# A change to a kernel

A Trainium2 kernel in raw Bass. Each change is traced through the code before it is run; then its result is given, and at the end why.

## The inputs

From the reference program:

~~~python
D_MODEL = 1024
BATCH = 1
SEQ = 256
DEPTH = 2
N_MIXERS = 2
HEAD_DIM = 64
N_HEADS = D_MODEL // HEAD_DIM
N_RWKV = (DEPTH + 1) // 2
N_MOBA = DEPTH // 2
DECAY_LORA = max(32, int(round(1.8 * D_MODEL ** 0.5 / 32)) * 32)
AAA_LORA = max(32, int(round(1.8 * D_MODEL ** 0.5 / 32)) * 32)
GATE_LORA = max(32, int(round(0.6 * D_MODEL ** 0.8 / 32)) * 32)
GN_EPS = HEAD_DIM * 1e-5
MOBA_BLOCK = 256
MOBA_TOPK = 3
Q_CHUNK = 128
ROPE_THETA = 10000.0
D_FF = -(-8 * D_MODEL // (3 * 256)) * 256
ALPHA = (2 * DEPTH) ** 0.25
BETA = (8 * DEPTH) ** -0.25
LN_EPS = 1e-5
DEPTH_2 = 1
N_MEM = 256
D_MIX = D_MODEL
ML_HEADS = 4
ML_DH = D_MIX // 2 // ML_HEADS
ML_W = ML_HEADS * ML_DH
ML_CHUNK = 64
CONV_W = 4
FX_HEADS = 8
FX_DH = (D_MIX - ML_W) // FX_HEADS
FX_W = FX_HEADS * FX_DH
Q_BLOCK = 128
X_HEADS = 4
X_DH = D_MODEL // X_HEADS
D_FF_2 = 4 * D_MODEL
EPS = 1e-6
IN_SIZES = (2 * ML_W, ML_W, ML_W, ML_HEADS, ML_HEADS, FX_W, FX_W, FX_W, FX_HEADS)
def setup_inputs(seed=0):
    out = dict(first_inputs(seed))
    for name, value in second_inputs(seed + 1).items():
        if name != "x":
            out[name + "_2"] = value
    return out
def setup_inputs(seed=0):
    import zlib
    import numpy as np
    out = dict(_drawn_inputs(seed))
    spreads = {}
    factors = {'rwkv_w1': 7.351,
     'rwkv_w2': 7.217,
     'rwkv_a0': 5.047,
     'rwkv_k_k': 7.266,
     'rwkv_k_a': 4.284,
     'rwkv_gn_g': 4.895,
     'rwkv_gn_b': 7.794,
     'ml_conv_b_2': 8.0,
     'ml_b_i_2': 64.0,
     'ml_b_f_2': 31.176,
     'fx_b_f_2': 26.648,
     'ln_x_2': 5.053,
     'ln_mem_2': 3.577}
    for name, (base, spread) in spreads.items():
        noise = np.random.default_rng([zlib.crc32(name.encode()), seed]).standard_normal(out[name].shape)
        drawn = base * np.exp(spread * noise) if base else spread * noise
        out[name] = __import__('jax').numpy.asarray(drawn.astype(out[name].dtype))
    for name, factor in factors.items():
        out[name] = (out[name] * factor).astype(out[name].dtype)
    return out
~~~

## The kernel

This version passes the check below. Parts that the changes do not touch are left out, as marked.

~~~python
from contextlib import ExitStack
import numpy as np
import concourse.bass as bass
from concourse import mybir
F32 = mybir.dt.float32
F32R = mybir.dt.float32r
ALU = mybir.AluOpType
ACT = mybir.ActivationFunctionType
AX_X = mybir.AxisListType.X
P = 128
T = 256
TT = T // P
C = 1024
KT = C // P
HD = 64
NEG = -1.0e30
SLAB = 2048
RAW = 3
WS = 3
# ... lines 20 to 25 left out
GLORA = 160
# ... lines 27 to 104 left out
PARAMS = [("rwkv_mu", 6 * KT), ("rwkv_w0", KT), ("rwkv_a0", KT), ("rwkv_k_k", KT), ("rwkv_k_a", KT),
# ... lines 106 to 108 left out
PCOL = {}
for _name, _n in PARAMS:
    PCOL[_name] = sum(n for _, n in PARAMS[:len(PCOL)])
N_PARAMS = sum(n for _, n in PARAMS)
# ... lines 113 to 119 left out
    at, out = 0, {}
# ... lines 121 to 129 left out
def build(nc, d, out, upto=99):
    plan, first = weight_plan()
    n_slabs = len(plan)
    with ExitStack() as ctx:
        def sb(name, shape, dt=F32, where=None):
            return (where or ctx).enter_context(nc.sbuf_tensor(name, shape, dt))
        def sem(name):
            return ctx.enter_context(nc.semaphore(name))
        ps = ctx.enter_context(nc.psum_tensor("ps", [P, 8, 512], F32))
        w_raw = sb("w_raw", [P, RAW, SLAB])
        w_hi = sb("w_hi", [P, WS, SLAB], F32R)
        w_lo = sb("w_lo", [P, WS, SLAB], F32R)
        x_tm = sb("x_tm", [P, TT, C])
        mix_hi = sb("mix_hi", [P, KT, T], F32R)
        mix_lo = sb("mix_lo", [P, KT, T], F32R)
        cols_b, n_b = const_columns("base")
        base_c = sb("base_c", [P, n_b])
        par = sb("par", [P, N_PARAMS])
# ... lines 148 to 157 left out
        ident = base_c[:, 0:P]
        causal = base_c[:, P:4 * P]
        with ExitStack() as a_rw:
# ... lines 161 to 164 left out
            v_tm = sb("v_tm", [P, TT, C], where=a_rw)
            cols_r, n_r = const_columns("rwkv")
            rw_c = sb("rw_c", [P, n_r], where=a_rw)
            lora_wa = sb("lora_wa", [2 * LORA, T], where=a_rw)
            sw, av, kk = (sb(n, [P, 16, P], where=a_rw) for n in ("sw", "av", "kk"))
            sig_g = sb("sig_g", [P, T], where=a_rw)
            sig_g2 = sb("sig_g2", [GLORA - P, T], where=a_rw)
            with ExitStack() as a:
# ... lines 173 to 179 stand in the diff
            a1 = v_tm[:, 0, KT * LORA:2 * KT * LORA].rearrange("p (k n) -> p k n", k=KT)
            g1 = x_tm[:, :, :].rearrange("p t c -> p (t c)")[:, 0:KT * GLORA].rearrange("p (k n) -> p k n", k=KT)
            with ExitStack() as a:
                dd_m = [sb(f"dd_{n}", [P, TT, 2, 4, HB], where=a) for n in ("a", "b")]
                nt_m, w_m = (sb(n, [P, TT, 4, HB], where=a) for n in ("nt_m", "w_m"))
                off_m = [sb(f"off_{n}", [HB, TT, 4, HB], where=a) for n in ("a", "b")]
                rb = sb("rb", [P, 2, TT, 4, P], where=a)
                akrk_b = sb("akrk_b", [P, TT, 4, 2, P], where=a)
# ... lines 188 to 203 left out
            g_sb, y_sq, y_fm, y_sb = (w_raw[:, 1, 512 * n:512 * n + 512].rearrange("p (a b) -> p a b", a=m)
# ... lines 205 to 211 left out
        def rc(name, lo=0, n=None):
            at, m = cols_r[name]
            return rw_c[:, at + lo:at + (n or m)]
# ... lines 215 to 264 left out
        raw_loaded = [sem(f"raw_loaded{i}") for i in range(RAW)]
        hi_done, lo_done, slab_done = sem("hi_done"), sem("lo_done"), sem("slab_done")
        dve_step, act_step, pool_step = sem("dve_step"), sem("act_step"), sem("pool_step")
        consts_loaded, par_loaded, x_loaded, xt_loaded = (
            sem("consts_loaded"), sem("par_loaded"), sem("x_loaded"), [sem("xt_loaded0"), sem("xt_loaded1")])
        lora1_loaded, lora2_loaded = sem("lora1_loaded"), sem("lora2_loaded")
        out_stored = sem("out_stored")
        eps_set = sem("eps_set")
        def wait_slab(eng, i, r=0, per=0):
            eng.wait_ge(lo_done, i + 1 + r * per)
        def wview(w, i, kind):
            v = w[:, i % WS, :]
# ... lines 277 to 283 stand in the diff
        chain_ready, chain_taken = sem("chain_ready"), sem("chain_taken")
        side_ready, side_act, side_dve = sem("side_ready"), sem("side_act"), sem("side_dve")
        kk2_ready, rkr_ready, cum_ready, exp_done, prep_ready, growth_done, k_scale_ready = (
            sem(n) for n in ("kk2_ready", "rkr_ready", "cum_ready", "exp_done", "prep_ready", "growth_done", "k_scale_ready",))
        inv_ready = [sem(f"inv_ready{t}") for t in range(TT)]
        inv_taken = [sem(f"inv_taken{t}") for t in range(TT)]
        near_taken = [sem(f"near_taken{t}") for t in range(TT)]
        turned_taken = [sem(f"turned_taken{t}") for t in range(TT)]
        yvar_ready, ysd_ready, y_ready, rwkv_lo_done = (
            sem(n) for n in ("yvar_ready", "ysd_ready", "y_ready", "rwkv_lo_done"))
        rate_ready, rate_taken, norm_ready, norm_taken = (
            sem(n) for n in ("rate_ready", "rate_taken", "norm_ready", "norm_taken"))
        bonus_ready, gn_loaded, one_less_set = sem("bonus_ready"), sem("gn_loaded"), sem("one_less_set")
        gate_lora_loaded, kmod_ready, kk_ready, a_ready, ymean_ready, ysq_ready = (
            sem(n) for n in ("gate_lora_loaded", "kmod_ready", "kk_ready", "a_ready", "ymean_ready",
# ... lines 299 to 340 left out
        MIXES = [("r", 0), ("k", 2), ("w", 1), ("a", 4), ("v", 3), ("g", 5)]
        stat_ready, sd_ready, xn_ready, tr_ready, xfm_ready, xhi_ready, xlo_ready, xtm_ready = (
            sem(n) for n in ("stat_ready", "sd_ready", "xn_ready", "tr_ready", "xfm_ready", "xhi_ready",
                             "xlo_ready", "xtm_ready"))
        gain_loaded = sem("gain_loaded")
        ffn_act, ffn_taken, hid_hi_done, hid_ready = (
            sem(n) for n in ("ffn_act", "ffn_taken", "hid_hi_done", "hid_ready"))
        p_taken = sem("p_taken")
        late_loaded = sem("late_loaded")
        rot_ready, rope_done, scores_ready, masked_ready, exp_ready, p_ready, pt_ready, pt_taken = (
            sem(n) for n in ("rot_ready", "rope_done", "scores_ready", "masked_ready", "exp_ready", "p_ready",
                             "pt_ready", "pt_taken"))
        o_ready, o_taken, o_lo_done = sem("o_ready"), sem("o_taken"), sem("o_lo_done")
        conv_ready, silu_ready, gate_mm, gate_abs, gate_ln, gate_rows, gate_tr, gate_cols, em_ready = (
            sem(n) for n in ("conv_ready", "silu_ready", "gate_mm", "gate_abs", "gate_ln", "gate_rows", "gate_tr",
                             "gate_cols", "em_ready"))
        row_ready, row_taken, w_ready, ml_var, ml_sd, ml_ready, ml_tr, ml_fm = (
            sem(n) for n in ("row_ready", "row_taken", "w_ready", "ml_var", "ml_sd", "ml_ready", "ml_tr", "ml_fm"))
        bank_done = sem("bank_done")
        rstd_ready, xn0_ready, xn_act, xn_dve = sem("rstd_ready"), sem("xn0_ready"), sem("xn_act"), sem("xn_dve")
        mem_loaded, final_ready = sem("mem_loaded"), sem("final_ready")
# ... lines 362 to 399 left out
        def pcol(name, n=0):
            return par[:, PCOL[name] + n:PCOL[name] + n + 1]
        def chain(eng, s):
            count = [0]
            def link(ins):
                count[0] += 1
                ins.then_inc(s, 1)
                eng.wait_ge(s, count[0])
# ... lines 408 to 410 left out
        def _(sp):
            def load_g(g):
                at = slice(256 * g, 256 * g + 256)
                for dst, src in ((g2, d["g2"][0:P]), (g2b, d["g2"][P:GLORA])):
                    sp.dma_start(dst[:, :], src[:, at]).then_inc(gate_lora_loaded, 16)
                if g:
                    sp.wait_ge(y_ready, g)
                for dst, src in ((gn_g, d["gn_g"]), (gn_b, d["gn_b"])):
                    sp.dma_start(dst[:, :], src[:, at].partition_broadcast(P)).then_inc(gn_loaded, 16)
# ... lines 420 to 431 stand in the diff
                    sp.wait_ge(mix_lo_done, 4)
                    load_g(0)
            for g in range(1, 4):
                if g == 3:
                    sp.wait_ge(chain_ready, chain_at(2, C_Y1) + 1)
                    sp.dma_start(x_tm[:, :, :], d["x"]).then_inc(x_loaded, 16)
                sp.wait_ge(side_ready, side_at(g - 1, S_G) + 1)
                load_g(g)
                if g == 1:
                    load(17)
            sp.wait_ge(rwkv_lo_done, 3)
            load(16)
            rounds = (n_slabs - 18) // 6
            with sp.Fori(0, rounds) as r:
# ... lines 446 to 449 left out
            for n, (t, at) in enumerate(((0, slice(0, C)), (1, slice(0, 512)), (1, slice(512, C)))):
                sp.wait_ge(final_ready, n + 1)
                sp.dma_start(out[:, t, at], xn[:, t, at]).then_inc(out_stored, 16)
            sp.wait_ge(out_stored, 48)
        @block.scalar
        def _(act):
            link = chain(act, act_step)
            def hi(i, r=0, per=0):
                if i >= n_slabs:
                    return
                act.wait_ge(raw_loaded[i % RAW], 16 * (i // RAW + 1) + r * (16 * per // RAW))
                if i >= WS:
                    act.wait_ge(slab_done, i - WS + 1 + r * per)
                nc.scalar.copy(w_hi[:, i % WS, :], w_raw[:, i % RAW, :]).then_inc(hi_done, 1)
            def take_proj(i):
                act.wait_ge(slab_done, i + 1)
                n, g = i // 4, i % 4
                if n == 2:
                    nc.scalar.copy(v_tm[:, :, 256 * g:256 * g + 256],
                                   ps[:, v_bank(i), :].rearrange("p (a b) -> p a b", a=2)).then_inc(proj_taken, 1)
                else:
                    dst = (r_fm, k_fm)[n]
                    nc.scalar.copy(dst[:, 4 * g:4 * g + 4, :],
                                   ps[:, i % 4, :].rearrange("p (a b) -> p a b", a=4)).then_inc(proj_taken, 1)
                if i < 9:
                    hi(i + WS)
# ... lines 476 to 499 stand in the diff
            def chain_bank(g, k):
                n = chain_at(g, k)
                act.wait_ge(chain_ready, n + 1)
                return ps[:, n % 2, :]
            def side(g, k):
                n = side_at(g, k)
                act.wait_ge(side_ready, n + 1)
                return ps[:, side_bank(n), :]
            def squares(g):
                act.wait_ge(mixed_ready, 7)
                act.wait_ge(proj_taken, 5 + g)
                for m in range(2):
                    at = slice(4 * g + 2 * m, 4 * g + 2 * m + 2)
                    ins = nc.scalar.activation(k_squared[:, at, :], k_fm[:, at, :], ACT.Square,
                                               scale=pcol("rwkv_k_k", 2 * g + m))
                ins.then_inc(kk2_ready, 1)
            def key_scale(g):
# ... lines 517 to 520 left out
                for m in range(2):
                    ins = nc.scalar.activation(kmod[:, 2 * m:2 * m + 2, :], av[:, 4 * g + 2 * m:4 * g + 2 * m + 2, :], ACT.Identity,
                                               scale=pcol("rwkv_k_a", 2 * g + m),
                                               bias=one_less_ka[:, 2 * g + m:2 * g + m + 1])
                ins.then_inc(k_scale_ready, 1)
            def growth(g):
# ... lines 527 to 530 left out
                nc.scalar.activation(mid_plus[:, :], cum[:, :, P // 2 - 1], ACT.Copy, scale=DECAY)
                link(nc.scalar.activation(mid_minus[:, :], cum[:, :, P // 2 - 1], ACT.Copy, scale=-DECAY))
# ... lines 533 to 547 left out
            def hi_half(i, q):
                act.wait_ge(raw_loaded[i % RAW], 16 * (i // RAW + 1))
                act.wait_ge(slab_done, i - WS + 1)
                at = slice(1024 * q, 1024 * q + 1024)
                ins = nc.scalar.copy(w_hi[:, i % WS, at], w_raw[:, i % RAW, at])
                if q:
                    ins.then_inc(hi_done, 1)
            def take_rates(g):
                for q, (name, dst) in enumerate((("rwkv_w0", sw), ("rwkv_a0", av))):
                    act.wait_ge(rate_ready, 2 * g + q + 1)
                    z = ps[:, RATE_BANKS[g][q], :]
                    for m in range(2):
                        ins = nc.scalar.activation(dst[:, 4 * g + 2 * m:4 * g + 2 * m + 2, :], z[:, T * m:T * m + T].rearrange(
                            "p (t c) -> p t c", t=2), ACT.Sigmoid, bias=pcol(name, 2 * g + m))
# ... lines 562 to 566 left out
            def side_step(g, k):
                z = side(g, k)
                if k == S_BON:
                    ins = nc.scalar.copy(bon[:, g, :], z[:, 0:8])
                elif k == S_BK:
                    ins = nc.scalar.copy(bk_tm[:, :, :, :].rearrange("p a b c -> p (a b c)"), z)
                elif k == S_G:
                    if g == 0:
                        act.wait_ge(lo_done, 14)
                    ins = nc.scalar.copy((g_sb if g < 3 else g_last)[:, :, :], z.rearrange("p (a b) -> p a b", a=2))
                else:
# ... lines 578 to 581 left out
                    nc.scalar.copy((y_fm if g < 3 else y_last_fm)[:, :, f], z)
                    ins = nc.scalar.copy(mix_hi[:, 2 * g:2 * g + 2, f], z)
                ins.then_inc(side_act, 1)
            def chain_step(g, k):
                z = chain_bank(g, k)
                low, high = slice(0, HB), slice(HB, P)
                if k in (C_U0, C_U1):
                    ins = nc.scalar.copy(u_m[low, :], z[low, 0:256])
                elif k in (C_V0, C_V1):
                    ins = nc.scalar.copy(u_m[high, :], z[high, 0:256])
                elif k in (C_SA0, C_SA1):
                    ins = nc.scalar.copy(sa_m[low, k == C_SA1, :], z[low, 0:256])
                elif k in (C_SB0, C_SB1):
                    ins = nc.scalar.copy(sa_m[high, k == C_SB1, :], z[high, 0:256])
                elif k == C_ST:
                    for m in range(2):
                        ins = nc.scalar.activation(state[:, m, :], z[:, HD * m:HD * m + HD], ACT.Copy,
                                                   scale=sdec[:, g, m:m + 1])
                else:
                    t = int(k == C_Y1)
                    ins = nc.scalar.copy((y_sb if g < 3 else y_last)[:, 4 * t:4 * t + 4, :], z[:, 0:256].rearrange("p (h c) -> p h c", h=4))
                ins.then_inc(chain_taken, 1)
            def take_near(g):
                n = side_at(g, S_NT)
                act.wait_ge(side_ready, n + 1)
                nc.scalar.copy(nt_m[:, :, :, :].rearrange("p t h c -> p (t h c)"), ps[:, side_bank(n), :]).then_inc(side_act, 1)
            def take_turned(g, slot, t):
                act.wait_ge(inv_taken[t], SLOTS * g + slot + 1)
                nc.scalar.copy(by_bank(dd_m[g % 2][:, t, 1]), level_banks(t, 1)).then_inc(turned_taken[t], 1)
# ... lines 611 to 618 left out
            act.wait_ge(lora1_mm, 2)
# ... lines 620 to 625 left out
            take_proj(5)
            decay(0)
            squares(1)
            take_proj(6)
            squares(2)
            take_norm(1)
            take_proj(7)
            take_norm(2)
            squares(3)
            take_proj(8)
            take_norm(3)
            take_near(0)
            take_proj(9)
            for g in range(4):
                for slot in range(SLOTS):
# ... lines 641 to 650 left out
                    if g < 3:
                        if slot == 0:
                            key_scale(g + 1)
                        elif slot == 1:
                            growth(g + 1)
                        elif slot == 3:
                            decay(g + 1)
                        elif slot == NEAR_SLOT:
                            take_near(g + 1)
                    if (g, slot) == (0, 7):
                        take_proj(10)
                    elif (g, slot) == (0, 9):
                        take_proj(11)
# ... lines 664 to 666 left out
            for k in LAST_CHAIN:
                chain_step(3, k)
                if k == C_ST:
                    hi(first["rwkv_o"] + WS)
                elif k == C_U1:
                    last_deviation(0)
                elif k == C_SA1:
                    side_step(3, S_G)
                elif k == C_V1:
                    side_step(2, S_YT)
            side_step(3, S_YT)
            hi(first["rwkv_o"] + 1 + WS)
            last_deviation(1)
            side_step(3, S_YU)
            def after(i, r=0, per=0):
                hi(i + WS, r, per)
# ... lines 683 to 702 left out
            def normalized(q, t, src):
# ... lines 704 to 708 left out
                else:
                    ins = nc.scalar.activation(xn[:, t, at], src[:, t, at], ACT.Copy, scale=rstd[:, t:t + 1])
                ins.then_inc(xn_act if t else xn0_ready, 1)
            def to_features(q, k):
                name, g_at, b_at, e, mean = NORMS[q]
                act.wait_ge(tr_ready, KT * FM_NORMS.index(q) + 2 * (k // 2) + 2)
                if q not in BY_PARTS and q != 5:
                    return nc.scalar.activation(x_hi[:, k, :], feature_tile(q, k), ACT.Copy, scale=pcol(g_at[0], g_at[1] + k))
                if b_at:
                    return nc.scalar.activation(x_fm[:, k, :], feature_tile(q, k), ACT.Identity,
                                                scale=pcol(g_at[0], g_at[1] + k), bias=pcol(b_at[0], b_at[1] + k))
                return nc.scalar.activation(x_fm[:, k, :], feature_tile(q, k), ACT.Copy, scale=pcol(g_at[0], g_at[1] + k))
            def high_part(k, n):
                nc.scalar.copy(x_hi[:, k:k + n, :], x_fm[:, k:k + n, :]).then_inc(xhi_ready, n)
# ... lines 723 to 775 left out
            def ffn(name):
                s0, n, h0, per, rounds = FFN[name]
                slabs = per * (2 if name == "ff2" else 3)
                def step(j, r=0):
                    up, down = ffn_slabs(name, j)
                    if j < n:
# ... lines 782 to 793 left out
                        nc.scalar.copy(hid_hi[:, j % 2, :], hid[:, j % 2, :]).then_inc(hid_hi_done, 1)
# ... lines 795 to 807 left out
            def take(n, i, dst, scale=1.0):
                act.wait_ge(slab_done, i + 1)
                nc.scalar.activation(dst, ps[:, n % 3, :].rearrange("p (a b) -> p a b", a=2), ACT.Copy,
# ... lines 811 to 819 left out
            def take_pt(u, dst, n):
                act.wait_ge(pt_ready, u + 1)
                nc.scalar.copy(dst[:, u % 4, 0:n], ps[:, 4 + u % 4, 0:n]).then_inc(pt_taken, 1)
            def take_o(o, bank, o_sb, f2, ready=None):
# ... lines 824 to 826 left out
                z = ps[:, bank, :].rearrange("p (a b) -> p a b", a=2)
                nc.scalar.copy(o_sb[:, :, :], z)
                nc.scalar.copy(mix_hi[:, f2, :], z).then_inc(o_taken, 1)
            load_gain("mix", 0, 0)
# ... lines 831 to 867 left out
            load_gain("mix", 1, 2)
# ... lines 869 to 889 left out
            nc.scalar.copy(tc[:, :, :], ps[:, 3, 0:P].rearrange("p (a b) -> p a b", a=2)).then_inc(gate_cols, 1)
# ... lines 891 to 907 left out
            def take_memory(n):
# ... lines 909 to 912 left out
                nc.scalar.copy(dst, z).then_inc(p_taken, 1)
# ... lines 914 to 934 left out
            for b in range(2):
                act.wait_ge(ml_fm, b + 1)
                nc.scalar.copy(mix_hi[:, 2 * b:2 * b + 2, :], se_o[:, :, :]).then_inc(o_taken, 1)
# ... lines 938 to 965 left out
        def _(pool):
# ... lines 967 to 979 left out
            def outputs(g):
# ... lines 981 to 983 left out
                plink(tt(y_sb[:, :, :], y_sb[:, :, :], along(ymean[:, :], HD), ALU.subtract))
                tt(y_sq[:, :, :], y_sb[:, :, :], y_sb[:, :, :], ALU.mult).then_inc(ysq_ready, 1)
                pool.wait_ge(yvar_ready, g + 1)
                plink(nc.gpsimd.tensor_scalar(yrs[:, :], yvar[:, :], 1.0 / HD, GN_EPS, ALU.mult, ALU.add))
# ... lines 988 to 995 left out
                plink(tt(flat(y_sb), flat(y_sb), over(gn_b[:, :], TT), ALU.add))
                plink(tt(flat(y_sb), flat(y_sb), flat(y_sq), ALU.add))
# ... lines 998 to 1015 left out
            plink(tt(offset, offset, over(gn_b[:, :], TT), ALU.add))
# ... lines 1017 to 1019 left out
            def gain_offset(q, t, n):
                at = slice(512 * n, 512 * n + 512)
                plink(nc.gpsimd.tensor_tensor(x_tm[:, t, at], xn[:, t, at], gain[:, 0, at], ALU.mult))
                ins = nc.gpsimd.tensor_tensor(x_tm[:, t, at], x_tm[:, t, at], gain[:, 1, at], ALU.add)
# ... lines 1024 to 1036 left out
        def _(dve):
            link = chain(dve, dve_step)
            V = nc.vector
            for n, e in enumerate((LN_EPS, GN_EPS, RMS_EPS)):
                ins = V.memset(eps_c[:, n:n + 1], e)
            link(ins)
            def lo(i, r=0, per=0):
                if i >= n_slabs:
                    return
                dve.wait_ge(hi_done, i + 1 + r * per)
# ... lines 1047 to 1083 stand in the diff
            mix(5)
            lo(7)
            dve.wait_ge(slab_done, 4)
            mix_low(2, 4, mix_lo, mix_hi)
            dve.wait_ge(consts_loaded, 32)
            dve.wait_ge(par_loaded, 16)
            V.tensor_scalar(one_less_ka[:, :], par[:, PCOL["rwkv_k_a"]:PCOL["rwkv_k_a"] + KT], -1.0, 1.0, ALU.mult, ALU.add)\
             .then_inc(one_less_set, 1)
            for k in range(KT):
                ins = V.tensor_scalar(rk_sel[:, k, :], rc("headsel"), pcol("rwkv_r_k", k), None, ALU.mult)
            link(ins)
            flat = lambda t: t.rearrange("p a b -> p (a b)")
            def decays(g):
# ... lines 1097 to 1100 left out
                else:
                    dve.wait_ge(mix_lo_done, 4)
                V.tensor_tensor_scan(flat(cum), rc("reset"), flat(sw[:, k4, :]), 0.0, ALU.mult, ALU.add).then_inc(cum_ready, 1)
# ... lines 1104 to 1106 left out
            def normalized_k(g, m):
# ... lines 1108 to 1111 left out
                V.scalar_tensor_tensor(kk[:, at, :], k_fm[:, at, :], pcol("rwkv_k_k", 2 * g + m), norm_k[:, at, :],
# ... lines 1113 to 1121 left out
            def y_mean(g):
                dve.wait_ge(chain_taken, chain_at(g, C_Y1) + 1)
                link(V.tensor_reduce(ymean[:, :], y_sb[:, :, :], AX_X, ALU.add))
                V.tensor_scalar(ymean[:, :], ymean[:, :], 1.0 / HD, None, ALU.mult).then_inc(ymean_ready, 1)
            def y_variance(g):
                dve.wait_ge(ysq_ready, g + 1)
                V.tensor_reduce(yvar[:, :], y_sq[:, :, :], AX_X, ALU.add).then_inc(yvar_ready, 1)
            def mix_out_low(g, k=S_YT):
                wait_side(dve, side_at(g, k))
                f = slice(0, T) if g < 3 else tok(int(k == S_YU))
                V.tensor_tensor(mix_lo[:, 2 * g:2 * g + 2, f], (y_fm if g < 3 else y_last_fm)[:, :, f], mix_hi[:, 2 * g:2 * g + 2, f].bitcast(F32),
                                ALU.subtract).then_inc(rwkv_lo_done, 1)
            def last_statistics(t):
# ... lines 1135 to 1137 left out
                link(V.tensor_reduce(mean, y, AX_X, ALU.add))
                link(V.scalar_tensor_tensor(y, along(mean, HD), -1.0 / HD, y, ALU.mult, ALU.add))
                link(V.tensor_tensor(y2, y, y, ALU.mult))
                V.tensor_reduce(last_var[:, at], y2, AX_X, ALU.add).then_inc(yvar_ready, 1)
            def last_outputs(t):
# ... lines 1143 to 1150 left out
                V.tensor_tensor(flat2, flat2, e_pos[:, 2 * t:2 * t + 2, :].rearrange("p a c -> p (a c)"), ALU.add)\
                 .then_inc(y_ready, 1)
            def take_scores(g):
# ... lines 1154 to 1159 left out
                for t in range(TT):
                    four = dd[:, t, 0, :, :]
                    V.tensor_tensor(four, four, over(rc("ident_h"), 4), ALU.add).then_inc(near_taken[t], 1)
# ... lines 1163 to 1176 left out
            def take_half_level(g, slot):
                n, dd = slot // 2 + 1, dd_m[g % 2]
                for t in range(TT):
# ... lines 1180 to 1183 left out
                    else:
                        d = by_bank(dd[:, t, 0])
                        V.tensor_tensor(d, level_banks(t, 0), d, ALU.add).then_inc(inv_taken[t], 1)
            def lo_quarter(i, q):
                at = slice(512 * q, 512 * q + 512)
                dve.wait_ge(hi_done, i + 1)
                ins = V.tensor_tensor(w_lo[:, i % WS, at], w_raw[:, i % RAW, at], w_hi[:, i % WS, at].bitcast(F32), ALU.subtract)
                if q == 3:
                    ins.then_inc(lo_done, 1)
# ... lines 1193 to 1196 left out
            lo(8)
            a_tilde(0)
            lo(9)
            for m in range(2):
                normalized_k(1, m)
            lo(10)
# ... lines 1203 to 1205 left out
            for g in range(4):
                for slot in range(SLOTS):
# ... lines 1208 to 1214 left out
                    elif (g, slot) == (1, 6):
# ... lines 1216 to 1221 left out
                    if g < 3:
                        if slot == 0:
                            decays(g + 1)
                        elif slot == 1:
                            modified_k(g + 1)
                        elif slot == 4:
                            a_tilde(g + 1)
                    if g:
                        if slot == 6:
                            y_mean(g - 1)
                        elif slot == 8:
                            y_variance(g - 1)
            lo(first["rwkv_o"] + WS)
# ... lines 1235 to 1240 left out
            lo(first["rwkv_o"] + 1 + WS)
            mix_out_low(3, S_YU)
            def after(i, r=0, per=0):
                lo(i + WS, r, per)
            def add_product(src, scale, t, n, last_slab, product, base=0):
# ... lines 1246 to 1250 left out
                return V.scalar_tensor_tensor(at, at, scale, ps[:, base + 2 * t + n, :], ALU.mult, ALU.add)
# ... lines 1252 to 1263 left out
            def normalized(q, t, at, src):
                dve.wait_ge(rstd_ready, 2 * q + t + 1)
                if NORMS[q][4]:
                    ins = V.tensor_scalar(xn[:, t, at], src[:, t, at], mv[:, t, 0:1], rstd[:, t:t + 1],
                                          ALU.subtract, ALU.mult)
# ... lines 1269 to 1271 left out
            def to_features(q, k):
                name, g_at, b_at, e, mean = NORMS[q]
                dve.wait_ge(tr_ready, KT * FM_NORMS.index(q) + 2 * (k // 2) + 2)
                if b_at:
                    return V.tensor_scalar(x_fm[:, k, :], feature_tile(q, k), pcol(g_at[0], g_at[1] + k),
                                           pcol(b_at[0], b_at[1] + k), ALU.mult, ALU.add)
                return V.tensor_scalar(x_fm[:, k, :], feature_tile(q, k), pcol(g_at[0], g_at[1] + k), None, ALU.mult)
            def low_part(q, k, n, ready):
                dve.wait_ge(xhi_ready, KT * FM_NORMS.index(q) + ready)
                V.tensor_tensor(x_lo[:, k:k + n, :], x_fm[:, k:k + n, :], x_hi[:, k:k + n, :].bitcast(F32), ALU.subtract)\
                 .then_inc(xlo_ready, n)
            def features(q):
                if q not in BY_PARTS:
                    g_at = NORMS[q][1]
                    for k in range(KT):
                        dve.wait_ge(xhi_ready, KT * FM_NORMS.index(q) + 2 * (k // 2) + 2)
                        V.scalar_tensor_tensor(x_lo[:, k, :], feature_tile(q, k), pcol(g_at[0], g_at[1] + k),
                                               x_hi[:, k, :].bitcast(F32), ALU.mult, ALU.subtract).then_inc(xlo_ready, 1)
# ... lines 1290 to 1325 left out
            def last_of_first_model(scale, last_slab, product):
                def centred(t, at):
                    return V.scalar_tensor_tensor(x_tm[:, t, at], x_tm[:, t, at], mv[:, t, 0:1], gain[:, 0, at],
                                                  ALU.subtract, ALU.mult)
                def scaled(t, at):
                    dve.wait_ge(rstd_ready, 6 + t + 1)
                    V.scalar_tensor_tensor(x_tm[:, t, at], x_tm[:, t, at], rstd[:, t:t + 1], gain[:, 1, at],
                                           ALU.mult, ALU.add).then_inc(stat_ready, 1)
# ... lines 1334 to 1365 left out
            def ffn(name):
                s0, n, h0, per, rounds = FFN[name]
                slabs = per * (2 if name == "ff2" else 3)
                def step(j, r=0):
                    up, down = ffn_slabs(name, j)
                    if j < n:
# ... lines 1372 to 1389 left out
                        V.tensor_tensor(hid_lo[:, j % 2, :], hid[:, j % 2, :], hid_hi[:, j % 2, :].bitcast(F32),
                                        ALU.subtract).then_inc(hid_ready, 1)
# ... lines 1392 to 1403 left out
            def masked(u, s, tiles, mask):
                dve.wait_ge(scores_ready, u + 1)
                for t, c0, c1 in tiles:
                    n = 2 * (u % 4) + t
                    ins = V.tensor_tensor_reduce(out=s[:, u % 4, c0:c1], in0=ps[:, 4 + u % 4, c0:c1], in1=mask(u, t, c0, c1),
                                                 scale=1.0, scalar=-3.0e38, op0=ALU.add, op1=ALU.max,
# ... lines 1410 to 1420 left out
            def out_low(o, o_sb, f2):
                dve.wait_ge(o_taken, o + 1)
                V.tensor_tensor(mix_lo[:, f2, :], o_sb[:, :, :], mix_hi[:, f2, :].bitcast(F32),
                                ALU.subtract).then_inc(o_lo_done, 1)
# ... lines 1425 to 1437 left out
            def rope(g, n):
# ... lines 1439 to 1444 left out
                V.tensor_tensor(dst[:, :, :], dst[:, :, :], rt[:, :, :], ALU.add).then_inc(rope_done, 1)
# ... lines 1446 to 1483 left out
            link(V.tensor_scalar(zf[:, :], ps[0:12, 3, 0:T], gate_bf[:, :], None, ALU.add))
            link(V.tensor_scalar(gi[0:4, :], ps[0:4, 3, T:2 * T], gate_bi[:, :], None, ALU.add))
# ... lines 1486 to 1488 left out
            link(V.tensor_tensor(zf[:, :], zf[:, :], za[:, :], ALU.subtract))
            link(V.tensor_tensor_scan(gst[0:12, :], ones_t[:, :], zf[:, :], 0.0, ALU.mult, ALU.add))
            link(V.tensor_tensor(gi[0:4, :], gi[0:4, :], gst[0:4, :], ALU.subtract))
# ... lines 1492 to 1500 left out
            for k in range(KT):
                ins = V.tensor_scalar(conv_out[:, k, :], conv_in[:, k, 0:T], pcol("ml_conv_w_2", k), pcol("ml_conv_b_2", k),
                                      ALU.mult, ALU.add)
            link(ins)
            for n in range(1, 4):
# ... lines 1506 to 1508 left out
                for k in range(KT):
                    ins = V.scalar_tensor_tensor(conv_out[:, k, :], conv_in[:, k, n:n + T], pcol("ml_conv_w_2", KT * n + k),
                                                 conv_out[:, k, :], ALU.mult, ALU.add)
# ... lines 1512 to 1519 left out
            for t in range(TT):
                ins = V.tensor_tensor(em[:, 4 * t:4 * t + 4], tc[:, t, 0:4], tc[:, t, 32:36], ALU.add)
            ins.then_inc(em_ready, 1)
            def rows(u, n):
                dve.wait_ge(row_ready, n + 1)
                for t, c0, c1 in CAUSAL:
                    z = ps[:, 3, 0:c1 - c0]
                    dst = bias[:, u, c0:c1]
                    if n < 4:
                        ins = V.scalar_tensor_tensor(dst, z, tc[:, t, 32 + n:33 + n], causal[:, c0:c1], ALU.subtract, ALU.add)
                    else:
                        link(V.tensor_scalar(dst, z, -1.0, tc[:, t, n:n + 1], ALU.mult, ALU.add))
                        ins = V.tensor_tensor(dst, dst, causal[:, c0:c1], ALU.add)
# ... lines 1533 to 1553 left out
            for u in range(4):
                dve.wait_ge(scores_ready, U_ML + u + 1)
                dve.wait_ge(w_ready, u + 1)
                for t, c0, c1 in CAUSAL:
                    ins = V.tensor_tensor_reduce(out=se_s[:, u, c0:c1], in0=ps[:, 4 + u, c0:c1], in1=bias[:, u, c0:c1],
                                                 scale=1.0, scalar=0.0, op0=ALU.mult, op1=ALU.add,
# ... lines 1560 to 1580 left out
            V.tensor_reduce(ml_rs[:, :], ml_sq, AX_X, ALU.add).then_inc(ml_var, 1)
# ... lines 1582 to 1591 left out
            for b in range(2):
                dve.wait_ge(ml_tr, b + 1)
                dve.wait_ge(o_lo_done, O_FX + 1 + b)
                for m in range(2):
                    ins = V.tensor_scalar(se_o[:, m, :], ps[:, b, T * m:T * m + T], pcol("ml_norm_2", 2 * b + m), None, ALU.mult)
# ... lines 1597 to 1628 left out
        def _(pe):
            def three(out, hi_l, lo_l, hi_r, lo_r, start, stop):
                nc.tensor.matmul(out, hi_l, hi_r, start=start, stop=False)
                nc.tensor.matmul(out, hi_l, lo_r, start=False, stop=False)
                return nc.tensor.matmul(out, lo_l, hi_r, start=False, stop=stop)
            def wide_fm(i, hi_x, lo_x, bank, r=0, per=0):
                wait_slab(pe, i, r, per)
                wh, wl = wview(w_hi, i, "wide"), wview(w_lo, i, "wide")
                for m in range(2):
                    for k in range(KT):
                        f = slice(P * m, P * m + P)
# ... lines 1640 to 1649 stand in the diff
                        last = three(ps[:, bank, T * m:T * m + T], wh[:, k, f], wl[:, k, f], hi_x[:, k, :], lo_x[:, k, :],
                                     n == 0 and m == 0, n == KT - 1 and m == 1)
                last.then_inc(slab_done, 1)
            def wide_tm(i, hi_x, lo_x, bank):
                wait_slab(pe, i)
                wh, wl = wview(w_hi, i, "wide"), wview(w_lo, i, "wide")
                for t in range(TT):
                    for k in range(KT):
                        f = slice(P * t, P * t + P)
                        last = three(ps[:, bank, T * t:T * t + T], hi_x[:, k, f], lo_x[:, k, f], wh[:, k, :], wl[:, k, :],
                                     k == 0, k == KT - 1)
                last.then_inc(slab_done, 1)
            def tall_unit(i, hi_x, lo_x, start, stop, t, n, base=0):
                wh, wl = wview(w_hi, i, "tall"), wview(w_lo, i, "tall")
                for k in range(2):
                    f, c = slice(P * t, P * t + P), slice(512 * n, 512 * n + 512)
                    last = three(ps[:, base + 2 * t + n, :], hi_x[:, k, f], lo_x[:, k, f], wh[:, k, c], wl[:, k, c],
# ... lines 1667 to 1669 left out
                elif stop:
                    last.then_inc(bank_done, 1)
            def tall(i, hi_x, lo_x, start, r=0, per=0):
                wait_slab(pe, i, r, per)
                for t in range(TT):
                    for n in range(2):
                        tall_unit(i, hi_x, lo_x, start, False, t, n)
            mm = nc.tensor.matmul
            fence = chain(pe, pe_step)
            for i in range(4):
# ... lines 1680 to 1688 stand in the diff
            last.then_inc(lora1_mm, 1)
            def chain_bank(g, k):
                n = chain_at(g, k)
                if n >= 2:
                    pe.wait_ge(chain_taken, n - 1)
                return ps[:, n % 2, :]
            def free_side(n):
                if n >= 2:
# ... lines 1697 to 1702 left out
            def side_step(g, k):
# ... lines 1704 to 1712 left out
                elif k == S_BK:
# ... lines 1714 to 1717 left out
                elif k == S_G:
# ... lines 1719 to 1722 left out
                elif k in PAIRS:
# ... lines 1724 to 1782 left out
            def chain_step(g, k):
# ... lines 1784 to 1797 left out
                elif k in (C_SA0, C_SA1, C_SB0, C_SB1):
                    half = halves_of(int(k in (C_SB0, C_SB1)))
                    pe.wait_ge(chain_taken, chain_at(g, k))
                    pe.wait_ge(inv_taken[t], SLOTS * (g + 1))
                    for s, h in enumerate(HEADS):
                        last = mm(z[half, HD * h:HD * h + HD], dd[half, t, 0, s, :], u_m[half, HD * h:HD * h + HD],
                                  start=True, stop=True)
                elif k in (C_V0, C_V1):
# ... lines 1806 to 1809 left out
                elif k == C_ST:
# ... lines 1811 to 1830 left out
            pe.wait_ge(mix_lo_done, 3)
            for i in range(4, 8):
                pe.wait_ge(proj_taken, i - 3)
                if i == 6:
                    pe.wait_ge(rate_taken, 8)
                wide_fm(i, rx_hi, rx_lo, i % 4)
                if i == 4:
                    pe.wait_ge(lora1_out, 1)
                    pe.wait_ge(lora2_loaded, 32)
                    pe.wait_ge(consts_loaded, 32)
                    decay_and_rate(0)
                    pe.wait_ge(proj_taken, 4)
                    decay_and_rate(1)
# ... lines 1844 to 1849 stand in the diff
                                      start=k == 0, stop=k == KT - 1)
                    last.then_inc(lora1_mm, 1)
                    pe.wait_ge(rate_taken, 2)
                    key_norm(0)
                    pe.wait_ge(rate_taken, 4)
                    decay_and_rate(3)
                elif i == 7:
                    key_norm(1)
                    key_norm(2)
            pe.wait_ge(mix_lo_done, 4)
            pe.wait_ge(proj_taken, 7)
            wide_tm(8, mix_hi, mix_lo, v_bank(8))
# ... lines 1862 to 1866 left out
            wide_tm(9, mix_hi, mix_lo, v_bank(9))
            pe.wait_ge(norm_taken, 4)
            pe.wait_ge(proj_taken, 10)
            def v_part(n):
# ... lines 1871 to 1873 left out
                wh, wl = wview(w_hi, i, "wide"), wview(w_lo, i, "wide")
                last = three(ps[:, v_bank(i), T * t:T * t + T], mix_hi[:, k, tok(t)], mix_lo[:, k, tok(t)], wh[:, k, :], wl[:, k, :],
# ... lines 1876 to 1917 left out
            def out_unit(i, t, n):
                wait_slab(pe, first["rwkv_o"] + i)
                wh, wl = wview(w_hi, first["rwkv_o"] + i, "tall"), wview(w_lo, first["rwkv_o"] + i, "tall")
                f, c = tok(t), slice(512 * n, 512 * n + 512)
                for k in range(2):
                    last = three(ps[:, 2 + 2 * t + n, :], mix_hi[:, 2 * i + k, f], mix_lo[:, 2 * i + k, f], wh[:, k, c], wl[:, k, c],
# ... lines 1924 to 1926 left out
                elif i == 3:
# ... lines 1928 to 1979 left out
            def product(section, count):
                pe.wait_ge(o_taken, count)
                part = lambda i: (mix_hi[:, 2 * i:2 * i + 2, :], mix_lo[:, 2 * i:2 * i + 2, :])
# ... lines 1983 to 1988 left out
            def ffn(name, q):
                s0, n, h0, per, rounds = FFN[name]
                slabs = per * (2 if name == "ff2" else 3)
                def step(j, r=0):
                    up, down = ffn_slabs(name, j)
                    if j < n:
                        if h0 + j >= 2:
                            pe.wait_ge(ffn_taken, h0 + j - 1 + r * per)
                        for m, i in enumerate(up):
                            if j == 0 and m == 0:
                                wide_as_ready(i, x_hi, x_lo, 4, k_order(q), xlo_ready)
# ... lines 2000 to 2017 left out
            def project(n, i, wide, order=None):
                if n >= 3:
                    pe.wait_ge(p_taken, max(n - 2, P_FIRST["x_q"]) if n >= P_FIRST["x_q"] else n - 2)
                if order:
                    wide_as_ready(i, x_hi, x_lo, n % 3, order, xlo_ready)
# ... lines 2023 to 2059 left out
            def moba_outputs(g):
                bank = 3 if g < 3 else 4
                if g < 3:
                    pe.wait_ge(rope_done, 2 * g + 4)
                for s, h in enumerate(HEADS):
# ... lines 2065 to 2067 left out
                    mm(ps[q, bank, T * m:T * m + T], v(0), ma_p[:, s, 0:T], start=True, stop=False)
                    last = mm(ps[q, bank, T * m + P:T * m + T], v(1), ma_p[:, s, T:T + P], start=False, stop=True)
                last.then_inc(o_ready, 1)
            def moba_unit(i, t, n):
                tall_unit(first["moba_o"] + i, mix_hi[:, 2 * i:2 * i + 2, :], mix_lo[:, 2 * i:2 * i + 2, :], i == 0, i == 3, t, n)
# ... lines 2073 to 2132 left out
            def memory_product(n):
                pe.wait_ge(p_taken, MEMORY_TAKEN[n])
                if n == 0:
                    wide_as_ready(memory_slab(0), x_hi, x_lo, MEMORY_BANK[0],
# ... lines 2137 to 2226 left out
            def mixed_unit(i, t, n):
                tall_unit(first["mix_o"] + i, mix_hi[:, 2 * i:2 * i + 2, :], mix_lo[:, 2 * i:2 * i + 2, :], i == 0, i == 3, t, n)
# ... lines 2229 to 2298 left out
    for which, names in CONST_SETS.items():
# ... lines 2300 to 2312 left out
~~~

## The check

Each version is built for the chip and then run in the instruction-level simulator with its race detector on. The run must end, and the outputs must be finite and agree with the reference within bounds. A version can fail by a data race, a semaphore race, a deadlock, NaN or inf, wrong values, a read of memory that it has not written, or a refusal by the build. The simulator fills memory that was never written with NaN and refuses most reads of bytes that still belong to an earlier tile. The race detector takes semaphore waits and drains, with what follows from them, as order. Queue order serves between TensorE's matmuls and transposes, except in the row-tile case below; on another engine it does not order a compute instruction's write after an earlier compute instruction's read, whatever the distance. It also counts as data races, when nothing orders them, two engines on one PSUM bank and 32-partition quadrant, reads included; two matmuls from different row tiles of one tiling mode into one bank and quadrant; and two Pool instructions in which different Q7 cores both read or both write the same 16 partitions, the cores being counted from each operand's start partition. A wait on an engine's compute instruction covers its earlier compute instructions. Most reads of SBUF or PSUM bytes last written under another tensor's name are refused, padding included.

## Change 1, to the kernel above

~~~diff
--- before.py
+++ after.py
@@ -173,7 +173,7 @@
                 rx_hi = sb("rx_hi", [P, KT, T], F32R, a)
                 rx_lo = sb("rx_lo", [P, KT, T], F32R, a)
                 xt = sb("xt", [P, KT, T], where=a)
-                xx = sb("xx", [P, KT, T], where=a)
+                less_mu = sb("less_mu", [P, KT * T], where=a)
                 mixed = sb("mixed", [P, 2, KT, T], where=a)
             wa2 = v_tm[:, 1, :]
             w1 = v_tm[:, 0, 0:KT * LORA].rearrange("p (k n) -> p k n", k=KT)
@@ -277,7 +277,9 @@
             return v.rearrange("p (k n) -> p k n", k=8 if kind == "wide" else 2)
         pe_step = sem("pe_step")
         HEADS = [0, 2, 1, 3]
-        mixed_ready = sem("mixed_ready")
+        mixed_ready, scaled_ready, mu_ready = sem("mixed_ready"), sem("scaled_ready"), sem("mu_ready")
+        first_raw, first_hi, first_lo = sem("first_raw"), sem("first_hi"), sem("first_lo")
+        gate1_loaded = sem("gate1_loaded")
         mix_hi_done, mix_lo_done = sem("mix_hi_done"), sem("mix_lo_done")
         lora1_mm, lora1_out = sem("lora1_mm"), sem("lora1_out")
         proj_taken = sem("proj_taken")
@@ -420,12 +422,14 @@
             sp.dma_start(par[:, :], d["params"]).then_inc(par_loaded, 16)
             for n, k in enumerate((slice(0, KT // 2), slice(KT // 2, KT))):
                 sp.dma_start(xt[:, k, :], d["xT"][:, k]).then_inc(xt_loaded[n], 16)
+                at = slice(SLAB // 2 * n, SLAB // 2 * n + SLAB // 2)
+                sp.dma_start(w_raw[:, 0, at], d["weights"][0][:, at]).then_inc(raw_loaded[0] if n else first_raw, 16)
             def load(i, r=0, per=0):
                 if i >= RAW:
                     wait_slab(sp, i - RAW, r, per)
                 src = d["weights"][i + r * per] if per else d["weights"][i]
                 sp.dma_start(w_raw[:, i % RAW, :], src).then_inc(raw_loaded[i % RAW], 16)
-            for i in range(16):
+            for i in range(1, 16):
                 load(i)
                 if i == 11:
                     sp.wait_ge(lora1_mm, 2)
@@ -476,24 +480,47 @@
             def mix_high(q, dst, k=slice(0, KT)):
                 act.wait_ge(mixed_ready, q + 1 + (k.stop == KT))
                 nc.scalar.copy(dst[:, k, :], mixed[:, q % 2, k, :]).then_inc(mix_hi_done, 1)
-            mix_high(0, mix_hi, slice(0, KT // 2))
-            hi(0)
-            mix_high(0, mix_hi, slice(KT // 2, KT))
+            def scale(q, ks=slice(0, KT)):
+                if q in (2, 3):
+                    act.wait_ge(mix_hi_done, q)
+                    act.wait_ge(mix_lo_done, q)
+                elif q in (4, 5):
+                    act.wait_ge(lora1_mm, 1)
+                for k in range(ks.start, ks.stop):
+                    at = KT * MIXES[q][1] + k
+                    nc.scalar.activation(mixed[:, q % 2, k, :], xt[:, k, :], ACT.Copy,
+                                         scale=less_mu[:, at:at + 1]).then_inc(scaled_ready, 1)
+            halves = (slice(0, KT // 2), slice(KT // 2, KT))
+            act.wait_ge(mu_ready, 1)
+            for n in range(2):
+                act.wait_ge(xt_loaded[n], 16)
+                scale(0, halves[n])
+                at = slice(SLAB // 2 * n, SLAB // 2 * n + SLAB // 2)
+                act.wait_ge(raw_loaded[0] if n else first_raw, 16)
+                nc.scalar.copy(w_hi[:, 0, at], w_raw[:, 0, at]).then_inc(hi_done if n else first_hi, 1)
+                mix_high(0, mix_hi, halves[n])
+            hi(1)
+            hi(2)
+            scale(1)
+            take_proj(0)
+            mix_high(1, rx_hi)
             nc.scalar.dma_start(w1[:, :, :], d["w1"]).then_inc(lora1_loaded, 16)
             nc.scalar.dma_start(a1[:, :, :], d["a1"]).then_inc(lora1_loaded, 16)
-            nc.scalar.dma_start(g1[:, :, :], d["g1"]).then_inc(lora1_loaded, 16)
+            scale(2)
+            scale(3)
+            take_proj(1)
+            take_proj(2)
+            nc.scalar.dma_start(g1[:, :, :], d["g1"]).then_inc(gate1_loaded, 16)
             for n, w in enumerate(("w2", "a2")):
                 nc.scalar.dma_start(wa2[LORA * n:LORA * n + LORA, :], d[w]).then_inc(lora2_loaded, 16)
-            nc.scalar.dma_start(base_c[:, :], d["const_base"]).then_inc(consts_loaded, 16)
-            nc.scalar.dma_start(rw_c[:, :], d["const_rwkv"]).then_inc(consts_loaded, 16)
-            hi(1)
-            hi(2)
-            mix_high(1, rx_hi)
-            for i in range(4):
-                take_proj(i)
+            take_proj(3)
             act.wait_ge(lora1_mm, 1)
             nc.scalar.activation(lora_wa[0:LORA, :], ps[0:LORA, 4, 0:T], ACT.Tanh)
             nc.scalar.copy(lora_wa[LORA:2 * LORA, :], ps[LORA:2 * LORA, 4, 0:T]).then_inc(lora1_out, 1)
+            scale(4)
+            nc.scalar.dma_start(base_c[:, :], d["const_base"]).then_inc(consts_loaded, 16)
+            nc.scalar.dma_start(rw_c[:, :], d["const_rwkv"]).then_inc(consts_loaded, 16)
+            scale(5)
             take_proj(4)
             act.wait_ge(slab_done, 4)
             mix_high(4, mix_hi)
@@ -1047,37 +1074,35 @@
                 V.tensor_tensor(w_lo[:, i % WS, :], w_raw[:, i % RAW, :], w_hi[:, i % WS, :].bitcast(F32),
                                 ALU.subtract).then_inc(lo_done, 1)
             def mix(q, ks=slice(0, KT)):
-                if q in (2, 3):
-                    dve.wait_ge(mix_hi_done, q)
-                    dve.wait_ge(mix_lo_done, q)
-                elif q in (4, 5):
-                    dve.wait_ge(lora1_mm, 1)
                 for k in range(ks.start, ks.stop):
-                    ins = V.scalar_tensor_tensor(mixed[:, q % 2, k, :], xx[:, k, :], pcol("rwkv_mu", KT * MIXES[q][1] + k),
-                                                 xt[:, k, :], ALU.mult, ALU.add)
+                    dve.wait_ge(scaled_ready, KT * q + k + 1)
+                    ins = V.scalar_tensor_tensor(mixed[:, q % 2, k, 1:T], xt[:, k, 0:T - 1],
+                                                 pcol("rwkv_mu", KT * MIXES[q][1] + k), mixed[:, q % 2, k, 1:T],
+                                                 ALU.mult, ALU.add)
                 ins.then_inc(mixed_ready, 1)
             def mix_low(n, q, dst, high, k=slice(0, KT)):
                 dve.wait_ge(mix_hi_done, n + 1 + (k.stop == KT))
                 V.tensor_tensor(dst[:, k, :], mixed[:, q % 2, k, :], high[:, k, :].bitcast(F32),
                                 ALU.subtract).then_inc(mix_lo_done, 1)
             dve.wait_ge(par_loaded, 16)
+            V.tensor_scalar(less_mu[:, 0:6 * KT], par[:, PCOL["rwkv_mu"]:PCOL["rwkv_mu"] + 6 * KT], -1.0, 1.0, ALU.mult, ALU.add)\
+             .then_inc(mu_ready, 1)
             halves = (slice(0, KT // 2), slice(KT // 2, KT))
             for n, k in enumerate(halves):
-                dve.wait_ge(xt_loaded[n], 16)
-                V.tensor_tensor(xx[:, k, 1:T], xt[:, k, 0:T - 1], xt[:, k, 1:T], ALU.subtract)
-                link(V.tensor_scalar(xx[:, k, 0:1], xt[:, k, 0:1], -1.0, None, ALU.mult))
                 mix(0, k)
-            mix_low(0, 0, mix_lo, mix_hi, halves[0])
-            lo(0)
-            mix_low(0, 0, mix_lo, mix_hi, halves[1])
+                at = slice(SLAB // 2 * n, SLAB // 2 * n + SLAB // 2)
+                dve.wait_ge(hi_done if n else first_hi, 1)
+                V.tensor_tensor(w_lo[:, 0, at], w_raw[:, 0, at], w_hi[:, 0, at].bitcast(F32), ALU.subtract)\
+                 .then_inc(lo_done if n else first_lo, 1)
+                mix_low(0, 0, mix_lo, mix_hi, k)
             lo(1)
+            lo(2)
             mix(1)
-            lo(2)
+            lo(3)
             mix_low(1, 1, rx_lo, rx_hi)
             mix(2)
-            lo(3)
+            mix(3)
             lo(4)
-            mix(3)
             lo(5)
             lo(6)
             mix(4)
@@ -1640,10 +1665,15 @@
                         last = three(ps[:, bank, T * m:T * m + T], wh[:, k, f], wl[:, k, f], hi_x[:, k, :], lo_x[:, k, :],
                                      k == 0, k == KT - 1)
                 last.then_inc(slab_done, 1)
-            def wide_as_ready(i, hi_x, lo_x, bank, order, x_ready):
-                wait_slab(pe, i)
+            def wide_as_ready(i, hi_x, lo_x, bank, order, x_ready, half=None):
+                if half:
+                    pe.wait_ge(half, 1)
+                else:
+                    wait_slab(pe, i)
                 wh, wl = wview(w_hi, i, "wide"), wview(w_lo, i, "wide")
                 for n, (k, count) in enumerate(order):
+                    if half and n == KT // 2:
+                        wait_slab(pe, i)
                     pe.wait_ge(x_ready, count)
                     for m in range(2):
                         f = slice(P * m, P * m + P)
@@ -1680,9 +1710,10 @@
                 if i:
                     wide_fm(i, mix_hi, mix_lo, i % 4)
                 else:
-                    wide_as_ready(i, mix_hi, mix_lo, 0, [(k, k // 4 + 1) for k in range(KT)], mix_lo_done)
+                    wide_as_ready(i, mix_hi, mix_lo, 0, [(k, k // 4 + 1) for k in range(KT)], mix_lo_done,
+                                  half=first_lo)
             pe.wait_ge(mixed_ready, 5)
-            pe.wait_ge(lora1_loaded, 48)
+            pe.wait_ge(lora1_loaded, 32)
             for k in range(KT):
                 for n, w in enumerate((w1, a1)):
                     last = mm(ps[LORA * n:LORA * n + LORA, 4, 0:T], w[:, k, :], mixed[:, n, k, :], start=k == 0, stop=k == KT - 1)
@@ -1844,6 +1875,7 @@
                     pe.wait_ge(proj_taken, 5)
                     decay_and_rate(2)
                     pe.wait_ge(mixed_ready, 7)
+                    pe.wait_ge(gate1_loaded, 16)
                     for lo_c, hi_c, at in ((0, P, 0), (P, GLORA, T)):
                         for k in range(KT):
                             last = mm(ps[0:hi_c - lo_c, 5, at:at + T], g1[:, k, lo_c:hi_c], mixed[:, 1, k, :],
~~~

### Trace

1. Hunks in order.
 - SBUF: `xx` [P, KT, T] becomes `less_mu` [P, KT*T].
 - New semaphores: `scaled_ready`, `mu_ready`, `first_raw`, `first_hi`, `first_lo`, `gate1_loaded`.
 - SP: slab 0 is loaded in two halves of 1024 columns (`first_raw`, then `raw_loaded[0]`); the loop starts at 1.
 - ACT: `scale(q)` writes `mixed[:, q % 2]` from `xt` and `less_mu`; slab 0's high part comes in halves; `hi`, `take_proj` and the DMAs are reordered; `g1` moves to `gate1_loaded`.
 - DVE: `less_mu` is computed; `mix` adds `mu * xt[t-1]` in place on columns 1:T; `lo` for slab 0 comes in halves.
 - PE: `wide_as_ready` gains `half`; `lora1_loaded` goes from 48 to 32; a `gate1_loaded` wait is added.

2. Space and names. KT*T = 2048 floats, the same 8 KiB per partition as `xx`, so later addresses do not move. Only columns 0:48 of `less_mu` are written, by `V.tensor_scalar(less_mu[:, 0:6 * KT], ...)` after `par_loaded` 16. The reads use `at = KT * MIXES[q][1] + k`, at most 8*5+7 = 47. ACT waits `mu_ready` 1 first. No unwritten byte is read.

3. Arithmetic. The old value was x + mu*(prev - x), and at t = 0 it was x - mu*x. The new one is (1-mu)*x from ACT over all T columns, plus mu*prev on 1:T. Column 0 keeps (1-mu)*x. Both agree. The in-place operand and output coincide element for element, and `xt[:, k, 0:T - 1]` is another tensor, so no shifted overlap arises. A [P,1] scale on `ACT.Copy` is a legal pointer operand by the Trainium skill's ScalarE page, and all operands are SBUF from partition 0.

4. Slab 0 in halves. Does each half cover what PE reads? The wide view is `(k n)` with n = 256, so k 0..3 are columns 0..1023, exactly half 0. PE waits `first_lo` 1, then at n == 4 `wait_slab(pe, 0)`, which is `lo_done` >= 1. DVE's half-0 subtraction waits `first_hi` 1 and half 1 waits `hi_done` 1. ACT waits `first_raw` 16 and `raw_loaded[0]` 16. Each half is therefore loaded, copied and subtracted before use, and the halves are disjoint bytes.

5. Counts after slab 0. `hi_done` = 1 and `lo_done` = 1 for slab 0, since the first halves use other names. `lo(1)` waits `hi_done` 2, as before. Slab 3 into raw slot 0 waits `lo_done` 1, set by DVE's second half, whose completion covers the first. `raw_loaded[0]` then reaches 32, the value `hi(3)` waits for. The Trainium skill's DMA page warns about two DMAs in flight on one semaphore; here the second starts only after the first was consumed, and `first_raw` has one DMA. The lora pair is waited at its full 32, the gate load at its full 16.

6. `mixed_ready`: `mix(0)` twice gives 2, then mix 1..5 give 3, 4, 5, 6, 7. `mix_high(0)` halves wait 1 and 2, `mix_high(1)` waits 3, `mix_high(4)` waits 6. PE waits 5 before the first lora and 7 before the gate. `scaled_ready` is ACT's alone: q = 0 gives 1..8, q = 2 gives 17..24, q = 5 gives 41..48, matching `KT * q + k + 1`.

7. Can a scale overwrite a `mixed` half still being read? `scale(2)` on half 0 waits `mix_hi_done` 2 and `mix_lo_done` 2, both halves of mix 0. `scale(3)` on half 1 waits 3 and 3, after `mix_high(1)` and `mix_low(1)`. `scale(4)` and `scale(5)` wait `lora1_mm` 1, after PE read both halves. DVE's own earlier reads are inside these chains, because its `mix` waits for the scale. The q = 1 scale touches a fresh half. No race here.

8. Deadlock, first trip. ACT scales k 0..3, copies half 0, then waits `mixed_ready` 1. DVE needs only scaled 1..4 to give it, then takes `first_hi`, and its `mix_low` takes `mix_hi_done` 1. The second half repeats with 8 and 2. No cycle.

9. Deadlock, middle. DVE runs `lo(1)`, `lo(2)` on `hi(1)`, `hi(2)`, then `mix(1)` on `scale(1)`. ACT's `take_proj(0)` waits `slab_done` 1, which needs only slab 0 and `mix_lo_done` 2. It then runs `hi(3)`, needing `slab_done` 1 and load 3. DVE's `lo(3)` waits `hi_done` 4, issued before ACT blocks in `mix_high(1)` on `mixed_ready` 3, which `mix(1)` gives earlier still. `scale(3)` needs `mix_low(1)`, placed before `mix(2)` on DVE. This closes.

10. Deadlock, last. DVE's `lo(4)`, `lo(5)`, `lo(6)` need `hi(4)`, `hi(5)`, `hi(6)`, inside `take_proj(1)`, `(2)`, `(3)`; these need `slab_done` 2, 3, 4, so `lo_done` 2, 3, 4, all earlier on DVE. ACT then waits `lora1_mm` 1; PE needs `mixed_ready` 5 (`mix(3)`, before `lo(4)`) and the two DMAs, already issued. `scale(4)` and `scale(5)` precede `take_proj(4)`, which runs `hi(7)`; DVE does `mix(5)` before `lo(7)`. PE's slab-4 step waits `consts_loaded` 32, and ACT issues those DMAs without needing slab 4's later steps. The gate's `mixed_ready` 7 follows.

11. Reused memory. `xt` and `less_mu` are now read by ACT as late as `scale(5)`, and later tensors overlay that scope. Is ACT's read ordered before a new writer? DVE's `mix(5)` waits scaled 48, so `mixed_ready` 7 implies ACT's reads are over. `squares` waits `mixed_ready` 7, and SP's `load_g(0)` follows `lora1_mm` 2, which PE issues after `mixed_ready` 7. DVE writers come after its own wait. Some overlay writers stand in left-out lines; any wait that covered DVE's former `mix(5)` reads also covers ACT's.

12. Early `take_proj` and PSUM. ACT reads bank 0 after `slab_done` 1 while PE writes bank 1; PE returns to bank 0 for slab 4 after `proj_taken` 1. `lora_wa` reads bank 4 after `lora1_mm`. `g1` lies in `x_tm`, whose bytes DVE's `take_pair` first overwrites in group 0, behind its `side_ready` wait on PE matmuls issued after the gate matmuls. These close.

13. Weighing. No fault was found. The riskiest new access is ACT overwriting `mixed` in `scale(2)`..`scale(5)`, closed by the `mix_hi_done`, `mix_lo_done` and `lora1_mm` waits inside `scale`. Next is ACT's late read of `xt`, closed by `dve.wait_ge(scaled_ready, KT * q + k + 1)`. The remaining risk lies in left-out lines. The forecast is that the version passes.

Verdict before the run: it passes the check (chance of passing: 88 in 100).

### Result

The version passed the check. It also gave the right result on a Trainium2 chip.

## Why change 1 passed

A near version failed with a semaphore race:

~~~text
SemaphoreRace: PE (I-4199) waits for semaphore $114 lora1_loaded >= 32, which can be met by Activation (I-228) (incremented it to 16), Activation (I-229) (incremented it to 32) and also by Activation (I-229) (incremented it to 32), Activation (I-260) (incremented it to 48): on hardware the wait may pass after either.
~~~

From that version to this one:

~~~diff
--- before.py
+++ after.py
@@ -280,4 +280,5 @@
         mixed_ready, scaled_ready, mu_ready = sem("mixed_ready"), sem("scaled_ready"), sem("mu_ready")
         first_raw, first_hi, first_lo = sem("first_raw"), sem("first_hi"), sem("first_lo")
+        gate1_loaded = sem("gate1_loaded")
         mix_hi_done, mix_lo_done = sem("mix_hi_done"), sem("mix_lo_done")
         lora1_mm, lora1_out = sem("lora1_mm"), sem("lora1_out")
@@ -510,5 +511,5 @@
             take_proj(1)
             take_proj(2)
-            nc.scalar.dma_start(g1[:, :, :], d["g1"]).then_inc(lora1_loaded, 16)
+            nc.scalar.dma_start(g1[:, :, :], d["g1"]).then_inc(gate1_loaded, 16)
             for n, w in enumerate(("w2", "a2")):
                 nc.scalar.dma_start(wa2[LORA * n:LORA * n + LORA, :], d[w]).then_inc(lora2_loaded, 16)
@@ -1875,5 +1876,5 @@
                     decay_and_rate(2)
                     pe.wait_ge(mixed_ready, 7)
-                    pe.wait_ge(lora1_loaded, 48)
+                    pe.wait_ge(gate1_loaded, 16)
                     for lo_c, hi_c, at in ((0, P, 0), (P, GLORA, T)):
                         for k in range(KT):
~~~

The place most likely to break was PE's wait for `w1` and `a1`, `lora1_loaded >= 32`. The change issues the `g1` load later on ACT, and PE first needs only the other two weights.

In the near version all three DMAs incremented `lora1_loaded`. Its message says the wait at 32 can be met by I-228 and I-229, or also by I-229 and I-260, the increment to 48. By program order I-260 is likely the `g1` load.

Nothing printed makes ACT wait for the `w1` and `a1` DMAs to land before it issues `g1`. The Trainium skill's DMA page gives the rule: a DMA's engines finish independently, so with DMAs sharing one semaphore in flight, a later one's increments can fill the count. PE could then read unlanded weights; on a chip the near version is not run.

The passing line is `nc.scalar.dma_start(g1[:, :, :], d["g1"]).then_inc(gate1_loaded, 16)`. Now only two DMAs reach `lora1_loaded`, so 32 is their full total. The gate matmuls wait on `pe.wait_ge(gate1_loaded, 16)`, the full count of one DMA. The kernel before the change also shared `lora1_loaded`, but PE waited for all three, 48, before reading.

The trace in hindsight. Step 5 decided it: it cites the DMA page's warning and finds "The lora pair is waited at its full 32, the gate load at its full 16", which is the property the near version lacked. The last step ranked the overwrite of `mixed` as riskiest instead; the near failure lay in the semaphore of step 5.

The slab, `mixed_ready` and `scaled_ready` counts recount as stated. Step 11 leaned on left-out lines for some later overlay writers; the pass settles that doubt for the simulator, and the chip run gave the right result.

To carry over. When a change lets a consumer wait for only some of the DMAs that increment one semaphore, check whether a later DMA can supply part of that count; a separate semaphore, or a wait for the full total, keeps it sound.
